# A change to a kernel

A Trainium2 kernel in raw Bass. Each change is traced through the code before it is run; then its result is given, and at the end why.

## The inputs

From the reference program:

~~~python
D_MODEL = 1024
BATCH = 1
SEQ = 256
DEPTH = 2
N_META = 16
D_FF = 2816
NORM_EPS = 1e-6
RET_HEADS = 4
RET_DK = 128
RET_DV = 128
RET_CHUNK = 128
GDN_HEADS = 4
GDN_DK = 128
GDN_DV = 128
GDN_CONV = 4
GDN_CHUNK = 64
GDN_QKV = 2 * GDN_HEADS * GDN_DK + GDN_HEADS * GDN_DV
SWA_HEADS = 8
SWA_KV_HEADS = 2
SWA_DH = 64
SWA_WINDOW = 128
SB_HEADS = 8
SB_DH = 64
ATT_BLOCK = 128
AB_WIDTHS = (RET_HEADS * RET_DK, RET_HEADS * RET_DK, RET_HEADS * RET_DV, RET_HEADS * RET_DV,
             GDN_QKV, GDN_HEADS * GDN_DV, GDN_HEADS, GDN_HEADS)
AB_IN = 2 * RET_HEADS * RET_DK + 2 * RET_HEADS * RET_DV + GDN_QKV + GDN_HEADS * GDN_DV + 2 * GDN_HEADS
AB_OUT = RET_HEADS * RET_DV + GDN_HEADS * GDN_DV
CD_WIDTHS = (SWA_HEADS * SWA_DH, SWA_KV_HEADS * SWA_DH, SWA_KV_HEADS * SWA_DH,
             SB_HEADS * SB_DH, SB_HEADS * SB_DH, SB_HEADS * SB_DH)
CD_IN = SWA_HEADS * SWA_DH + 2 * SWA_KV_HEADS * SWA_DH + 3 * SB_HEADS * SB_DH
_drawn_inputs = setup_inputs
def setup_inputs(seed: int = 0) -> dict:
    key = jax.random.key(seed)
    ks = jax.random.split(key, 16)
    f32 = jnp.float32
    n_even = (DEPTH + 1) // 2
    n_odd = DEPTH // 2
    def dense(k, shape, fan_in):
        return jax.random.normal(k, shape, f32) * fan_in ** -0.5
    x = jax.random.normal(ks[0], (BATCH, SEQ, D_MODEL), f32)
    meta_tokens = jax.random.normal(ks[1], (N_META, D_MODEL), f32)
    norm_gains = 1.0 + 0.01 * jax.random.normal(ks[2], (DEPTH, 6, D_MODEL), f32)
    ffn_w_gate = dense(ks[3], (DEPTH, 2, D_MODEL, D_FF), D_MODEL)
    ffn_w_up = dense(ks[4], (DEPTH, 2, D_MODEL, D_FF), D_MODEL)
    ffn_w_down = dense(ks[5], (DEPTH, 2, D_FF, D_MODEL), D_FF)
    ab_w_in = dense(ks[6], (n_even, D_MODEL, AB_IN), D_MODEL)
    ab_conv_w = dense(ks[7], (n_even, GDN_CONV, GDN_QKV), GDN_CONV)
    ab_a_log = jnp.log(jax.random.uniform(ks[8], (n_even, GDN_HEADS), f32, 1.0, 16.0))
    dt = jnp.exp(jax.random.uniform(ks[9], (n_even, GDN_HEADS), f32, math.log(1e-3), math.log(1e-1)))
    ab_dt_bias = dt + jnp.log(-jnp.expm1(-dt))
    ab_out_norm = 1.0 + 0.01 * jax.random.normal(ks[10], (n_even, GDN_DV), f32)
    ab_w_out = dense(ks[11], (n_even, AB_OUT, D_MODEL), AB_OUT)
    cd_w_in = dense(ks[12], (n_odd, D_MODEL, CD_IN), D_MODEL)
    cd_sinks = jax.random.normal(ks[13], (n_odd, SWA_HEADS), f32)
    cd_w_out = dense(ks[14], (n_odd, CD_OUT, D_MODEL), CD_OUT)
    return {"x": x, "meta_tokens": meta_tokens, "norm_gains": norm_gains,
            "ffn_w_gate": ffn_w_gate, "ffn_w_up": ffn_w_up, "ffn_w_down": ffn_w_down,
            "ab_w_in": ab_w_in, "ab_conv_w": ab_conv_w, "ab_a_log": ab_a_log, "ab_dt_bias": ab_dt_bias,
            "ab_out_norm": ab_out_norm, "ab_w_out": ab_w_out,
            "cd_w_in": cd_w_in, "cd_sinks": cd_sinks, "cd_w_out": cd_w_out}
def setup_inputs(seed=0):
    import zlib
    import numpy as np
    out = dict(_drawn_inputs(seed))
    spreads = {}
    factors = {'ab_out_norm': 8.0, 'cd_sinks': 8.0}
    for name, (base, spread) in spreads.items():
        noise = np.random.default_rng([zlib.crc32(name.encode()), seed]).standard_normal(out[name].shape)
        drawn = base * np.exp(spread * noise) if base else spread * noise
        out[name] = __import__('jax').numpy.asarray(drawn.astype(out[name].dtype))
    for name, factor in factors.items():
        out[name] = (out[name] * factor).astype(out[name].dtype)
    return out
~~~

## The kernel

This version passes the check below. Parts that the changes do not touch are left out, as marked.

~~~python
from contextlib import ExitStack
import concourse.bass as bass
from concourse import mybir
import numpy as np
F32 = mybir.dt.float32
F32R = mybir.dt.float32r
ALU = mybir.AluOpType
ACT = mybir.ActivationFunctionType
AX = mybir.AxisListType
P = 128
N_META = 16
SEQ = 256
T = N_META + SEQ
D = 1024
KD = D // P
FF = 2816
# ... lines 17 to 28 stand in the diff
EXP_SET = "natural_log_exp_and_others"
SILU_SET = "silu_and_others"
AB_IN = 4104
CD_IN = 2304
# ... lines 33 to 39 stand in the diff
N_MASKS = 8
UPPER, UPPER32, LOWER, LOWER32, DIAG16, MERGE = 0, 1, 2, 3, 4, 5
# ... lines 42 to 47 left out
AB_ROT, AB_V = range(0, 4), range(4, 6)
HS, DH = 8, 64
WINDOW = 128
NEG = -1e30
SB_TILES = [(0, 0), (P, P), (T - P, 2 * P)]
SBW = sum(T - q0 for _, q0 in SB_TILES)
# ... lines 54 to 85 left out
class Steps:
    def __init__(self, engine, sem):
        self.engine, self.sem, self.n, self.loop = engine, sem, 0, 0
    def done(self, ins):
        ins.then_inc(self.sem, 1)
        self.n += 1
        self.engine.wait_ge(self.sem, self.n + self.loop)
# ... lines 93 to 98 left out
def build(nc, a, c, out):
    ctx = ExitStack()
    place = [nc.sbuf_base + (-nc.sbuf_base) % 64]
    def at(name, shape, dtype, where):
        return nc.alloc_sbuf_tensor_at(name, shape, dtype, offset=where)
    def sb(name, free, dtype=F32, parts=P):
        size = 4
        for n in free:
            size *= n
        t = at(name, [parts, *free], dtype, place[0])
        place[0] += size + (-size) % 64
        return t
# ... lines 111 to 119 stand in the diff
        u_lo = sb("u_lo", [KD, T], F32R)
        ss = sb("ss", [T])
        lnv = sb("lnv", [T])
        rstd = sb("rstd", [2, T])
        ident = sb("ident", [P])
        ones = sb("ones", [P])
# ... lines 126 to 131 left out
        dt4 = sb("dt4", [HG])
        alog4 = sb("alog4", [HG])
        out_norm = sb("out_norm", [1])
# ... lines 135 to 141 stand in the diff
        hid_lo = at("hid_lo", [P, KF, T], F32R, arena + KF * T * 4)
        x_tok = at("x_tok", [P, 3, D], F32, arena)
        g_tok = at("g_tok", [12 * KD, P], F32, arena + 3 * D * 4)
# ... lines 145 to 147 left out
        place[0] = scratch
# ... lines 149 to 167 left out
        rot = sb("rot", [2, T])
        l2sq = sb("l2sq", [HG, T])
# ... lines 170 to 176 stand in the diff
        dT = sb("dT", [9, P])
        dN = sb("dN", [9, P])
# ... lines 179 to 184 left out
        S = sb("S", [HG, P])
# ... lines 186 to 190 left out
        place[0] = scratch
# ... lines 192 to 198 left out
        before = sb("before", [SBW])
        sinks8 = sb("sinks8", [2, HS])
        sinks2 = sb("sinks2", [2])
        cv_tok = sb("cv_tok", [3, P])
        sbv_tok = sb("sbv_tok", [3, HS * DH])
# ... lines 204 to 210 stand in the diff
        assert place[0] <= nc.sbuf_usable_end
        ps = ctx.enter_context(nc.psum_tensor("ps", [P, 8, BANK], F32))
        s_in = sem("inputs_loaded")
        s_const = sem("constants_loaded")
        s_ones = sem("ones_set")
        s_gT = sem("gains_transposed")
# ... lines 217 to 223 stand in the diff
        s_silu = sem("silu_ready")
        s_hid = sem("hidden_ready")
        s_prod = sem("hidden_product_ready")
        s_hhi = sem("hidden_hi_ready")
        s_gs = sem("gate_scaled")
        s_ytile = sem("last_output_tile_but_one")
        s_ysq0 = sem("first_tile_squared")
# ... lines 231 to 237 stand in the diff
        s_hsum = sem("h_squares_summed")
        s_pool = sem("pool_step")
        s_rstd = sem("rstd_ready")
# ... lines 241 to 243 left out
        s_dve = sem("dve_step")
# ... lines 245 to 362 left out
        subs, n, f = [], 0, 0
        for kind, layer in SUBLAYERS:
            subs.append((kind, n, layer, f))
            n += SIZES[kind]
            f += kind == "ffn"
        n_chunks = n
# ... lines 369 to 382 stand in the diff
            return slice(N_META if k >= len(subs) - 2 else 0, T)
        def rstd_two(slot, tok=slice(0, T)):
            return rstd[:, slot:slot + 1, tok].to_broadcast([P, 2, tok.stop - tok.start])
        def two(b, tok=slice(0, T)):
            return ps[:, b:b + 2, tok]
        def pair_banks(j):
            return 4 - 4 * (j % 2)
# ... lines 390 to 392 left out
        XB = 2
        @block.sync
        def _(sp):
            sp.dma_start(ident[:, :], c["c_ident"]).then_inc(s_const, 16)
            sp.dma_start(x_tok[:, 0, :], a["x"][0, 0:P, :]).then_inc(s_in, 16)
            sp.dma_start(x_tok[:, 1, :], a["x"][0, P:2 * P, :]).then_inc(s_in, 16)
            sp.dma_start(x_tok[0:N_META, 2, :], a["meta_tokens"]).then_inc(s_in, 16)
# ... lines 400 to 408 stand in the diff
                    wu = a["ffn_w_up"][layer, f % 2].rearrange("(k p) c -> p k c", p=P)
                    wd = a["ffn_w_down"][layer, f % 2].rearrange("(k p) c -> p k c", p=P)
                    with sp.Fori(0, NPAIR // 2) as i:
# ... lines 412 to 414 left out
                    if k == 0:
                        for dst, src in ((masks[:, :, :], c["c_masks"]), (swap[:, :], c["c_swap"]),
# ... lines 417 to 420 left out
                                         (alog4[:, :], a["ab_a_log"].to_broadcast([P, HG])),
                                         (out_norm[:, :], a["ab_out_norm"].rearrange("o p -> p o"))):
                            sp.dma_start(dst, src).then_inc(s_const, 16)
# ... lines 424 to 432 stand in the diff
                    for n, (what, m) in enumerate(AB_ROLE):
                        c0 = AB_FIRST[what] + m * CB
                        load(b + n, w_in[:, :, c0:c0 + CB])
                        if n == 4:
                            sp.wait_ge(s_used, NW + b + 1)
                            sp.wait_ge(s_hsum, k + 1)
                            sp.dma_start(rope[:, :, :], c["c_rope"]).then_inc(s_tab, 16)
                            sp.dma_start(decay[:, :, :], c["c_decay"]).then_inc(s_tab, 16)
# ... lines 441 to 443 left out
                if kind == "cd":
                    w_in = a["cd_w_in"][0].rearrange("(k p) c -> p k c", p=P)
                    w_out = a["cd_w_out"][0].rearrange("(k p) c -> p k c", p=P)
                    for n in range(CD_CHUNKS):
                        load(b + n, w_in[:, :, CD_ORDER[n] * CB:(CD_ORDER[n] + 1) * CB])
                        if n == 4:
# ... lines 450 to 454 left out
                            for h in range(4):
                                sp.dma_start(sinks2[h * TAIL:(h + 1) * TAIL, :],
                                             a["cd_sinks"][:, 2 * h:2 * h + 2].to_broadcast([TAIL, 2])).then_inc(s_cdtab, 16)
# ... lines 458 to 460 left out
            for g in range(2):
                cols = slice(g * BANK, (g + 1) * BANK)
                for t, copied in enumerate((s_oa, s_oc)):
                    sp.wait_ge(copied, g + 1)
                    sp.dma_start(out[0, t * P:(t + 1) * P, cols], o_tok[:, t, cols]).then_inc(s_out, 16)
            sp.wait_ge(s_out, 64)
        @block.gpsimd
# ... lines 468 to 490 stand in the diff
                    for t in (gq, gk, gv):
# ... lines 492 to 506 left out
                    pool.tensor_copy(small[:, 0, 0:HG].unsqueeze(2), eG[:, 4:8, P - 1:P]).then_inc(s_gdec, 1)
                if kind == "cd":
                    pool.wait_ge(s_used, NW + b + 1)
# ... lines 510 to 512 left out
                    for x in range(2):
# ... lines 514 to 529 stand in the diff
                g = gates[:, j % 2, :, ffn_tokens[f]]
                act.activation(g, g, ACT.Silu).then_inc(s_silu, 1)
            def hidden_hi(f, j, i=0):
                act.wait_ge(s_prod, 2 + NPAIR * f + j + 1 + i * 2)
                tok = ffn_tokens[f]
                act.activation(hid_hi[:, bass.ds(i * 4 + 2 * j, 2), tok], prod[:, j % 2, :, tok], ACT.Copy)\
                    .then_inc(s_hhi, 1)
            def y_block(k, i, n):
                q, layer, blk = NBLK * k + i, subs[k][2], block_at(subs[k][0], i)
                if q >= 2:
                    act.wait_ge(s_ss, q - 1)
                last, tok = i == NBLK - 1, out_tokens(k)
                if last:
                    act.wait_ge(s_ytile, k + 1)
                    act.activation(y_sq[:, q % 2, 0, tok], ps[:, 2 * blk, tok], ACT.Square).then_inc(s_ysq0, 1)
                    act.activation(yT[:, 2 * blk, tok], ps[:, 2 * blk, tok], ACT.Copy,
                                   scale=gain(layer, norm_of(k) + 1, 2 * blk))
                act.wait_ge(s_used, NW + n + 1)
                if last:
                    act.activation(y_sq[:, q % 2, 1, tok], ps[:, 2 * blk + 1, tok], ACT.Square).then_inc(s_ysq, 1)
                else:
                    act.activation(y_sq[:, q % 2, :, tok], two(2 * blk, tok), ACT.Square).then_inc(s_ysq, 1)
                for m in range(2 * blk + last, 2 * blk + 2):
                    act.activation(yT[:, m, tok], ps[:, m, tok], ACT.Copy, scale=gain(layer, norm_of(k) + 1, m))
            def inverse_root(slot, bank, log_scale, tok=slice(0, T)):
                step.done(act.activation(lnv[:, tok], ps[:, bank, tok], ACT.Ln, bias=EPS, scale=1.0 / D))
                act.activation(rstd[:, slot, tok], lnv[:, tok], ACT.Exp, bias=log_scale, scale=-0.5).then_inc(s_rstd, 1)
            def post_norm(k, kind):
# ... lines 558 to 570 stand in the diff
                act.wait_ge(s_m32, half + 1)
                if half == 0:
                    act.wait_ge(s_used, NW + subs[1][1] + AB_CHUNKS)
                m = slice(4 * (half % 2), 4 * (half % 2) + 4)
# ... lines 575 to 581 stand in the diff
                to = {"rg": rg, "gz": gz, "gq": gq, "gk": gk, "gv": gv}
                def l2_square(v, x, m, count):
                    act.wait_ge(s_csilu, (1, 2, 4)[v])
                    act.activation(l2sq[:, 0:count, :], x[:, m:m + count, 0:T], ACT.Square).then_inc(s_l2sq, 1)
# ... lines 586 to 666 left out
                for r in range(3):
                    for g, (lo_, hi_) in enumerate(GROUPS):
                        act.wait_ge(s_round, 3 * r + g + 1)
                        for z in range(2 if r < 2 else 1):
                            src = blocks(4 * g + z, lo_, hi_) if g < 2 else ps[:, 2, z * P:(z + 1) * P]
# ... lines 672 to 689 left out
            def cd(k, b):
# ... lines 691 to 724 left out
                for u in range(UNITS):
# ... lines 726 to 743 left out
                    src = ps[:, 6 + u % 2, :]
# ... lines 745 to 752 left out
                act.activation(u_hi[:, 0:4, :], yT[:, 0:4, :], ACT.Copy).then_inc(s_mhi, 1)
                stick_out(1)
                act.wait_ge(s_soc, 2)
                act.activation(u_hi[:, 4:8, :], yT[:, 4:8, :], ACT.Copy).then_inc(s_mhi, 1)
                out_projection(k, b + CD_CHUNKS)
            act.preload_act_table_set(EXP_SET)
            for g in range(2):
# ... lines 760 to 770 stand in the diff
                    silu(f, 0)
                    with act.Fori(0, (NPAIR - 3) // 2) as i:
                        for s in (1, 2):
                            hi(b + 2 * s + 1, i)
# ... lines 775 to 792 stand in the diff
                    cd(k, b)
                post_norm(k, kind)
            for g in range(2):
                act.wait_ge(s_oT, 2 * g + 1)
                act.activation(o_tok[:, 0, g * BANK:(g + 1) * BANK], ps[:, 2 + g, :], ACT.Copy).then_inc(s_oa, 1)
# ... lines 798 to 813 stand in the diff
                dve.wait_ge(s_used, NW + b + 2 * j + 1 + i * 4)
                dve.wait_ge(s_prod, NPAIR * f + j + 1 + i * 2)
                tok = ffn_tokens[f]
                dve.tensor_tensor(gates[:, j % 2, :, tok], two(pair_banks(j), tok), rstd_two(1, tok), ALU.mult)\
                    .then_inc(s_gs, 1)
            def product(b, f, j, i=0):
                dve.wait_ge(s_used, NW + b + 2 * j + 2 + i * 4)
                dve.wait_ge(s_silu, NPAIR * f + j + 1 + i * 2)
                dve.wait_ge(s_hid, NPAIR * f + j + 1 + i * 2)
                tok = ffn_tokens[f]
                to = prod[:, j % 2, :, tok]
                step.done(dve.tensor_tensor(to, gates[:, j % 2, :, tok], two(pair_banks(j) + 2, tok), ALU.mult))
                dve.tensor_tensor(to, to, rstd_two(1, tok), ALU.mult).then_inc(s_prod, 1)
            def hidden_lo(f, j, i=0):
                dve.wait_ge(s_hhi, NPAIR * f + j + 1 + i * 2)
                to, tok = bass.ds(i * 4 + 2 * j, 2), ffn_tokens[f]
                dve.tensor_tensor(hid_lo[:, to, tok], prod[:, j % 2, :, tok], hid_hi[:, to, tok].bitcast(F32), ALU.subtract)\
# ... lines 831 to 853 stand in the diff
                    dve.scalar_tensor_tensor(u_lo[:, m, :], hT[:, m, :], gain(layer, norm_of(k), m),
                                             u_hi[:, m, :].bitcast(F32), ALU.mult, ALU.subtract).then_inc(s_ulo, 1)
# ... lines 856 to 873 stand in the diff
                if q:
                    dve.wait_ge(s_conv, q)
                dve.wait_ge(s_used, NW + subs[1][1] + n + 1)
                dve.tensor_tensor(qraw[:, :, :], two(2 * (n % 2)), rstd_two(1), ALU.mult).then_inc(s_cx, 1)
# ... lines 878 to 883 left out
                for d in range(0 if own else 1, 4):
                    for m in range(2):
                        src = qraw[:, m, :]
# ... lines 887 to 894 left out
            def ab(k, b):
# ... lines 896 to 900 left out
                for st in range(AB_CHUNKS + 1):
# ... lines 902 to 963 left out
                    if 0 <= n < AB_CHUNKS and n not in AB_CONV:
                        what, m = AB_ROLE[n]
                        dst = qraw[:, :, :] if n in AB_ROT else {"rv": rv, "rg": rg, "gz": gz}[what][:, 2 * m:2 * m + 2, :]
# ... lines 967 to 1001 left out
                for g, (lo_, hi_) in enumerate(GROUPS):
                    src = blocks(4 + g, lo_, hi_) if g < 2 else ps[:, 7, 0:P].unsqueeze(1)
# ... lines 1004 to 1013 left out
                for g, (lo_, hi_) in enumerate(GROUPS):
                    src = blocks(g, lo_, hi_) if g < 2 else ps[:, 7, P:2 * P].unsqueeze(1)
# ... lines 1016 to 1025 left out
                for r in range(1, 4):
# ... lines 1027 to 1032 left out
                    for g, (lo_, hi_) in enumerate(GROUPS):
                        dve.wait_ge(s_round, 3 * r + g + 1)
                        src = [blocks(4 * g + 2 + z, lo_, hi_) if g < 2 else
# ... lines 1036 to 1075 left out
                for t, (c0, n) in enumerate(TOK):
                    src = blocks(t, 0, 4) if t < 2 else \
# ... lines 1078 to 1083 left out
            def cd(k, b):
# ... lines 1085 to 1122 left out
                for st in range(1, CD_CHUNKS + 1):
# ... lines 1124 to 1129 left out
                    bank = 2 * ((st - 1) % 2)
                    if c_ == 2:
                        for head in range(2):
                            src = slice(head * DH, (head + 1) * DH)
# ... lines 1134 to 1163 left out
            dve.tensor_copy(gains[:, :], ps[:, 0, 0:12 * KD]).then_inc(s_gains, 1)
# ... lines 1165 to 1167 left out
            for g in range(2):
                dve.wait_ge(s_xT, 3 * g + 3)
                for t, (n, c0) in ((0, (P, N_META)), (2, (N_META, 0))):
                    src = ps[:, XB + 2 * t + g, 0:4 * n].rearrange("p (m t) -> p m t", m=4)
# ... lines 1172 to 1179 stand in the diff
                    lo(b + 2)
                    dve.wait_ge(s_rstd, 2 * k + 1)
                    scale_gate(b, f, 0)
                    with dve.Fori(0, (NPAIR - 3) // 2) as i:
                        step.enter(i, 2)
                        for s in (1, 2):
                            lo(b + 2 * s + 1, i)
                            product(b, f, s - 1, i)
                            lo(b + 2 * s + 2, i)
# ... lines 1189 to 1209 stand in the diff
                    cd(k, b)
            make_input(len(subs), "none", 0)
# ... lines 1212 to 1214 left out
        @block.tensor
        def _(pe):
# ... lines 1217 to 1223 stand in the diff
                        wh, wl = w_hi[:, n % NW, w], w_lo[:, n % NW, w]
                        o = ps[:, bank + m, tok]
                        pe.matmul(o, wh, rhs_hi[:, kk, tok], start=first and kk == 0, stop=False)
                        pe.matmul(o, wh, rhs_lo[:, kk, tok], start=False, stop=False)
                        ins = pe.matmul(o, wl, rhs_hi[:, kk, tok], start=False, stop=last and kk == rows(n) - 1)
                    if final and m == 0:
                        ins.then_inc(s_ytile, 1)
# ... lines 1231 to 1256 stand in the diff
                tiles(b + 2 * j + 1, pair_banks(j) + 2, u_hi, u_lo, i, tok=ffn_tokens[f])
            def pre_norm_sum(k, kind):
                o = ps[:, sum_bank(kind), 0:T]
# ... lines 1260 to 1268 stand in the diff
                    wh, wl = w_hi[:, n % NW, w], w_lo[:, n % NW, w]
                    for w_, u_ in ((wh, u_hi), (wh, u_lo), (wl, u_hi)):
# ... lines 1271 to 1275 left out
            def ab(k, b):
# ... lines 1277 to 1287 left out
                for n in range(AB_CHUNKS):
                    if n >= 2:
                        if n - 2 in AB_CONV:
                            pe.wait_ge(s_cx, AB_CONV.index(n - 2) + 1)
# ... lines 1292 to 1298 stand in the diff
                    if n == 1:
                        pe.wait_ge(s_wba, 1)
                        pe.wait_ge(s_rstd, 2 * k + 1)
# ... lines 1302 to 1437 left out
                            ins = mm(ps[:, 4 * g + 3, c_], w1[:, q, :], XX[:, 1, q, :])
                        ins.then_inc(s_w2, 1)
# ... lines 1440 to 1446 stand in the diff
                    if t:
# ... lines 1448 to 1484 left out
                        ins = half_tile(n + i, 2 * block_at("ab", i), m, 1)
                    ins.then_inc(s_used, 1)
                for i in (2, 3):
                    tiles(n + i, 2 * block_at("ab", i), u_hi, u_lo, final=i == 3)
            def cd(k, b):
                def half(s):
# ... lines 1491 to 1521 left out
                def window_scores(u):
                    if u:
                        pe.wait_ge(s_wst, u)
                    for h in range(HS):
                        s_, t_ = h % 2, h // 2
                        q, kk = cq[half(s_), t_, :], kdup[half(s_), h // 4, :]
# ... lines 1528 to 1534 left out
                for n in range(CD_CHUNKS):
# ... lines 1536 to 1542 stand in the diff
                    if n in (2, 4):
# ... lines 1544 to 1546 left out
                pe.wait_ge(s_cdc, CD_CHUNKS)
# ... lines 1548 to 1558 left out
                for u in range(UNITS):
# ... lines 1560 to 1564 left out
                    for m in range(n):
                        src = unit_probs(u)[:, m, :]
# ... lines 1567 to 1596 left out
                n = b + CD_CHUNKS
                pe.wait_ge(s_wtc, UNITS)
# ... lines 1599 to 1605 stand in the diff
                            ins.then_inc(s_used, 1)
                for i in (2, 3):
                    tiles(n + i, 2 * block_at("cd", i), u_hi, u_lo, final=i == 3, tok=out_tokens(k))
            pe.wait_ge(s_const, 16)
            pe.wait_ge(s_in, 80)
            pe.transpose(ps[:, 0, 0:12 * KD], g_tok[:, :], ident[0:12 * KD, 0:12 * KD]).then_inc(s_gT, 1)
            pe.transpose(ps[:, 1, 0:4 * 12], cw_tok[:, :], ident[0:4 * 12, 0:4 * 12]).then_inc(s_cwT, 1)
            for g in range(2):
                for t, n in enumerate((P, P, N_META)):
                    for m in range(4):
                        src = x_tok[0:n, t, (4 * g + m) * P:(4 * g + m + 1) * P]
                        ins = pe.transpose(ps[:, XB + 2 * t + g, m * n:(m + 1) * n], src, ident[0:n, 0:n])
# ... lines 1618 to 1643 stand in the diff
                    cd(k, b)
# ... lines 1645 to 1651 stand in the diff
                    ins.then_inc(s_oT, 1)
# ... lines 1653 to 1665 left out
~~~

## The check

Each version is built for the chip and then run in the instruction-level simulator with its race detector on. The run must end, and the outputs must be finite and agree with the reference within bounds. A version can fail by a data race, a semaphore race, a deadlock, NaN or inf, wrong values, a read of memory that it has not written, or a refusal by the build. The simulator fills memory that was never written with NaN and refuses most reads of bytes that still belong to an earlier tile.

## Change 1, to the kernel above

~~~diff
--- before.py
+++ after.py
@@ -17,12 +17,13 @@
 KF = FF // P
 EPS = 1e-6
 CB = 256
-KH = KF // 2
-RAW = KH * CB
-NRAW = 4
-NW = 2
+RAW = KD * CB
+NW = 4
 NPAIR = FF // CB
 NBLK = D // CB
+THIRDS = ((0, 8), (8, 15), (15, 22))
+NT = len(THIRDS)
+NDOWN = NBLK * NT
 BANK = 512
 LN_HALF = float(np.log(0.5))
 LN_QSCALE = float(-0.5 * np.log(128.0))
@@ -33,7 +34,7 @@
 AB_CHUNKS = AB_IN // CB
 CD_CHUNKS = CD_IN // CB
 SUBLAYERS = [("ffn", 0), ("ab", 0), ("ffn", 0), ("ffn", 1), ("cd", 1), ("ffn", 1)]
-SIZES = {"ffn": 2 * NPAIR + 2 * NBLK, "ab": AB_CHUNKS + NBLK, "cd": CD_CHUNKS + NBLK}
+SIZES = {"ffn": 2 * NPAIR + NDOWN, "ab": AB_CHUNKS + NBLK, "cd": CD_CHUNKS + NBLK}
 HR = HG = 4
 TAIL = 32
 TP = 2 * P + TAIL
@@ -111,9 +112,10 @@
     def sem(name):
         return ctx.enter_context(nc.semaphore(name))
     with ctx:
-        raw = sb("raw", [NRAW, RAW])
+        ring = place[0]
+        raw = sb("raw", [NW, RAW])
+        w_lo = at("w_lo", [P, NW, RAW], F32R, ring)
         w_hi = sb("w_hi", [NW, RAW], F32R)
-        w_lo = sb("w_lo", [NW, RAW], F32R)
         hT = sb("hT", [KD, T])
         yT = sb("yT", [KD, T])
         u_hi = sb("u_hi", [KD, T], F32R)
@@ -135,7 +137,7 @@
         scratch = place[0]
         gates = sb("gates", [2, 2, T])
         prod = sb("prod", [2, 2, T])
-        y_sq = sb("y_sq", [2, 2, T])
+        y_sq = at("y_sq", [P, 2, 2, T], F32, scratch)
         h_sq = sb("h_sq", [KD // 2, 2, T])
         arena = place[0]
         hid_hi = at("hid_hi", [P, KF, T], F32R, arena)
@@ -170,7 +172,7 @@
         rv_tok = sb("rv_tok", [3, HR * P])
         attn = sb("attn", [HR, T + T - P + 16])
         ret = sb("ret", [HR, T])
-        l2r = raw[:, :, KD * CB:KD * CB + T]
+        l2r = sb("l2r", [HG, T])
         assert place[0] <= nc.sbuf_usable_end
         place[0] = gdn_place
         dmat = sb("dmat", [9, P])
@@ -204,7 +206,7 @@
         probs = sb("probs", [2, 4 * TP])
         probsT = sb("probsT", [8, P])
         wmx = sb("wmx", [2, 4, 8])
-        zs = [sb("zs", [4, SBW]), raw[:, :, KD * CB:KD * CB + SBW]]
+        zs = [sb("zs_0", [4, SBW]), sb("zs_1", [4, SBW])]
         lb = [sb("lb_0", [4, SBW]), sb("lb_1", [4, SBW])]
         lm = [sb("lm", [4, SBW]),
               yT[:, :, :].rearrange("p m t -> p (m t)")[:, 0:4 * SBW].rearrange("p (h c) -> p h c", c=SBW)]
@@ -217,7 +219,7 @@
         s_gains = sem("gains_ready")
         s_xT = sem("input_transposed")
         s_xc = sem("input_middle_copied")
-        s_raw = [sem(f"raw_loaded_{i}") for i in range(NRAW)]
+        s_raw = [sem(f"raw_loaded_{i}") for i in range(NW)]
         s_hi = sem("hi_split")
         s_lo = sem("lo_split")
         s_used = sem("chunk_used")
@@ -231,7 +233,6 @@
         s_ysq = sem("y_squared")
         s_ss = sem("y_squares_added")
         s_ysum = sem("y_sum_ready")
-        s_yr = sem("y_groups_scaled")
         s_h = sem("h_group_ready")
         s_hsq = sem("h_squared")
         s_hadd = sem("h_squares_added")
@@ -369,14 +370,17 @@
         def rows(n):
             for kind, b, _, _ in subs:
                 if b <= n < b + SIZES[kind]:
-                    return KH if kind == "ffn" and n - b >= 2 * NPAIR else KD
+                    if kind == "ffn" and n - b >= 2 * NPAIR:
+                        k0, k1 = THIRDS[(n - b - 2 * NPAIR) % NT]
+                        return k1 - k0
+                    return KD
         def gain(layer, s, m):
             g = (layer * 6 + s) * KD + m
             return gains[:, g:g + 1]
         def norm_of(k):
             return 2 * (k % 3)
         def sum_bank(kind):
-            return {"ffn": 1, "ab": 6, "cd": 7}[kind]
+            return {"ffn": 3, "ab": 6, "cd": 7}[kind]
         def tokens(k):
             return slice(N_META if k == len(subs) - 1 else 0, T)
         def out_tokens(k):
@@ -400,9 +404,9 @@
             sp.dma_start(cw_tok[:, :], a["ab_conv_w"][0].rearrange("k (m p) -> (k m) p", p=P)).then_inc(s_in, 16)
             sp.dma_start(g_tok[:, :], a["norm_gains"].rearrange("l s (m p) -> (l s m) p", p=P)).then_inc(s_in, 16)
             def load(n, src, i=0):
-                sp.wait_ge(s_lo, n + 1 + i * NRAW)
-                dst = raw[:, n % NRAW, 0:rows(n) * CB].rearrange("p (k c) -> p k c", c=CB)
-                sp.dma_start(dst, src).then_inc(s_raw[n % NRAW], 16)
+                sp.wait_ge(s_used, n + 1 + i * NW)
+                dst = raw[:, n % NW, 0:rows(n) * CB].rearrange("p (k c) -> p k c", c=CB)
+                sp.dma_start(dst, src).then_inc(s_raw[n % NW], 16)
             for k, (kind, b, layer, f) in enumerate(subs):
                 if kind == "ffn":
                     wg = a["ffn_w_gate"][layer, f % 2].rearrange("(k p) c -> p k c", p=P)
@@ -424,9 +428,8 @@
                     load(b + 2 * NPAIR - 2, wg[:, :, FF - CB:FF])
                     load(b + 2 * NPAIR - 1, wu[:, :, FF - CB:FF])
                     for blk in range(NBLK):
-                        for half in range(2):
-                            load(b + 2 * NPAIR + 2 * blk + half,
-                                 wd[:, half * KH:(half + 1) * KH, blk * CB:(blk + 1) * CB])
+                        for t, (k0, k1) in enumerate(THIRDS):
+                            load(b + 2 * NPAIR + NT * blk + t, wd[:, k0:k1, blk * CB:(blk + 1) * CB])
                 if kind == "ab":
                     w_in = a["ab_w_in"][0].rearrange("(k p) c -> p k c", p=P)
                     w_out = a["ab_w_out"][0].rearrange("(k p) c -> p k c", p=P)
@@ -468,23 +471,7 @@
         def _(pool):
             step = Steps(pool, s_pool)
             pool.memset(ones[:, :], 1.0).then_inc(s_ones, 1)
-            def scale_y(k):
-                pool.wait_ge(s_rstd, 2 * k)
-                for g in (2, 3):
-                    m, tok = slice(2 * g, 2 * g + 2), out_tokens(k - 1)
-                    pool.tensor_tensor(yT[:, m, tok], yT[:, m, tok], rstd_two(0, tok), ALU.mult).then_inc(s_yr, 1)
             for k, (kind, b, _, _) in enumerate(subs):
-                if k:
-                    scale_y(k)
-                pool.wait_ge(s_lo, NRAW + b + 1)
-                pool.wait_ge(s_hi, b + 2)
-                cols = slice(0, KD * CB)
-                pool.tensor_tensor(w_lo[:, (b + 1) % NW, cols], raw[:, (b + 1) % NRAW, cols],
-                                   w_hi[:, (b + 1) % NW, cols].bitcast(F32), ALU.subtract).then_inc(s_lo, 1)
-                for g in range(1, KD // 2):
-                    pool.wait_ge(s_hsq, KD // 2 * k + g + 1)
-                    step.done(pool.tensor_tensor(h_sq[:, 0, :, :], h_sq[:, 0, :, :], h_sq[:, g, :, :], ALU.add))
-                pool.tensor_tensor(h_sq[:, 0, 0, :], h_sq[:, 0, 0, :], h_sq[:, 0, 1, :], ALU.add).then_inc(s_hadd, 1)
                 if kind == "ab":
                     pool.wait_ge(s_used, NW + b + 1)
                     pool.wait_ge(s_hsum, k + 1)
@@ -514,16 +501,15 @@
                         pool.wait_ge(s_ae, x + 1)
                         pool.tensor_tensor(zs[x][:, :, :], zs[x][:, :, :],
                                            before[:, :].unsqueeze(1).to_broadcast([P, 4, SBW]), ALU.mult).then_inc(s_am, 1)
-            scale_y(len(subs))
         @block.scalar
         def _(act):
             step = Steps(act, s_act)
             def hi(n, i=0):
                 if n >= n_chunks:
                     return
-                act.wait_ge(s_raw[n % NRAW], 16 * (n // NRAW + 1) + i * 16)
-                act.wait_ge(s_used, n + 1 + i * 4)
-                act.activation(w_hi[:, n % NW, 0:rows(n) * CB], raw[:, n % NRAW, 0:rows(n) * CB], ACT.Copy)\
+                act.wait_ge(s_raw[n % NW], 16 * (n // NW + 1) + i * 16)
+                act.wait_ge(s_used, n + 1 + i * NW)
+                act.activation(w_hi[:, n % NW, 0:rows(n) * CB], raw[:, n % NW, 0:rows(n) * CB], ACT.Copy)\
                     .then_inc(s_hi, 1)
             def silu(f, j, i=0):
                 act.wait_ge(s_gs, NPAIR * f + j + 1 + i * 2)
@@ -558,13 +544,19 @@
                 act.wait_ge(s_ysum, k + 1)
                 inverse_root(0, 0, LN_HALF if kind == "ffn" else 0.0, out_tokens(k))
             def pre_norm(k, kind, layer, b):
+                def square(g):
+                    act.activation(h_sq[:, g, :, :], hT[:, 2 * g:2 * g + 2, :], ACT.Square).then_inc(s_hsq, 1)
                 for g in range(KD // 2):
-                    act.wait_ge(s_h, KD // 2 * k + g + 1)
                     for m in (2 * g, 2 * g + 1):
+                        act.wait_ge(s_h, KD * k + m + 1)
                         act.activation(u_hi[:, m, :], hT[:, m, :], ACT.Copy, scale=gain(layer, norm_of(k), m))\
                             .then_inc(s_uhi, 1)
-                    act.activation(h_sq[:, g, :, :], hT[:, 2 * g:2 * g + 2, :], ACT.Square).then_inc(s_hsq, 1)
-                hi(b + 2)
+                    if g == 1:
+                        hi(b + 2)
+                    if g >= 2:
+                        square(g - 2)
+                square(2)
+                square(3)
                 act.wait_ge(s_hsum, k + 1)
                 inverse_root(1, sum_bank(kind), 0.0)
             def split_hi(half):
@@ -575,7 +567,7 @@
                 act.activation(u_hi[:, m, :], yT[:, m, :], ACT.Copy).then_inc(s_mhi, 1)
             def out_projection(k, b):
                 for blk in range(NBLK):
-                    hi(b + blk + 2) if blk < 3 else None
+                    hi(b + blk + 2)
                     y_block(k, blk, b + blk)
             def ab(k, b):
                 act.preload_act_table_set(SILU_SET)
@@ -760,11 +752,9 @@
                 act.wait_ge(s_xT, 3 * g + 2)
                 act.activation(hT[:, 4 * g:4 * g + 4, N_META + P:N_META + 2 * P],
                                ps[:, XB + 2 + g, :].rearrange("p (m t) -> p m t", m=4), ACT.Copy).then_inc(s_xc, 1)
-                if g == 0:
-                    hi(0)
+                hi(g)
             act.wait_ge(s_gains, 1)
             for k, (kind, b, layer, f) in enumerate(subs):
-                hi(b + 1)
                 pre_norm(k, kind, layer, b)
                 if kind == "ffn":
                     act.preload_act_table_set(SILU_SET)
@@ -775,18 +765,19 @@
                             hi(b + 2 * s + 2, i)
                             hidden_hi(f, s - 1, i)
                             silu(f, s, i)
-                    for s in range(NPAIR - 2, NPAIR + NBLK):
+                    for s in range(NPAIR - 2, NPAIR):
                         hi(b + 2 * s + 1)
-                        if s == NPAIR:
-                            hidden_hi(f, s - 1)
-                            act.preload_act_table_set(EXP_SET)
-                        if s > NPAIR:
-                            y_block(k, s - NPAIR - 1, b + 2 * s - 1)
                         hi(b + 2 * s + 2)
-                        if s < NPAIR:
-                            hidden_hi(f, s - 1)
-                            silu(f, s)
-                    y_block(k, NBLK - 1, b + SIZES[kind] - 1)
+                        hidden_hi(f, s - 1)
+                        silu(f, s)
+                    hi(b + 2 * NPAIR + 1)
+                    hidden_hi(f, NPAIR - 1)
+                    act.preload_act_table_set(EXP_SET)
+                    for blk in range(NBLK):
+                        n = b + 2 * NPAIR + NT * blk
+                        for t in range(NT):
+                            hi(n + t + 2)
+                        y_block(k, blk, n + NT - 1)
                 elif kind == "ab":
                     ab(k, b)
                 else:
@@ -798,16 +789,13 @@
         @block.vector
         def _(dve):
             step = Steps(dve, s_dve)
-            dve.sem_inc(s_lo, NRAW)
             dve.sem_inc(s_hid, 2)
             dve.sem_inc(s_prod, 2)
             def lo(n, i=0):
                 if n >= n_chunks:
                     return
-                if n in [b + 2 for _, b, _, _ in subs]:
-                    dve.wait_ge(s_lo, NRAW + n)
-                dve.wait_ge(s_hi, n + 1 + i * 4)
-                src, dst = raw[:, n % NRAW, 0:rows(n) * CB], w_lo[:, n % NW, 0:rows(n) * CB]
+                dve.wait_ge(s_hi, n + 1 + i * NW)
+                src, dst = raw[:, n % NW, 0:rows(n) * CB], w_lo[:, n % NW, 0:rows(n) * CB]
                 dve.tensor_tensor(dst, src, w_hi[:, n % NW, 0:rows(n) * CB].bitcast(F32), ALU.subtract)\
                     .then_inc(s_lo, 1)
             def scale_gate(b, f, j, i=0):
@@ -831,23 +819,24 @@
                     .then_inc(s_hid, 1)
             def add_squares(k, blk):
                 q, tok = NBLK * k + blk, out_tokens(k)
-                dve.wait_ge(s_ysq0, k + 1) if blk == NBLK - 1 else dve.wait_ge(s_ysq, q + 1)
+                last = blk == NBLK - 1
+                dve.wait_ge(s_ysq0, k + 1) if last else dve.wait_ge(s_ysq, q + 1)
                 if blk == 0:
                     if k:
                         dve.wait_ge(s_ysum, k)
                     dve.tensor_tensor(ss[:, tok], y_sq[:, q % 2, 0, tok], y_sq[:, q % 2, 1, tok], ALU.add).then_inc(s_ss, 1)
-                else:
-                    dve.wait_ge(s_ss, q)
-                    step.done(dve.tensor_tensor(ss[:, tok], ss[:, tok], y_sq[:, q % 2, 0, tok], ALU.add))
-                    dve.wait_ge(s_ysq, q + 1)
-                    dve.tensor_tensor(ss[:, tok], ss[:, tok], y_sq[:, q % 2, 1, tok], ALU.add).then_inc(s_ss, 1)
-            def update_h(k, g):
-                m, tok = slice(2 * g, 2 * g + 2), out_tokens(k - 1)
-                if g < 2:
-                    step.done(dve.tensor_tensor(yT[:, m, tok], yT[:, m, tok], rstd_two(0, tok), ALU.mult))
-                else:
-                    dve.wait_ge(s_yr, 2 * k - 3 + g)
-                dve.tensor_tensor(hT[:, m, tok], hT[:, m, tok], yT[:, m, tok], ALU.add).then_inc(s_h, 1)
+                    return
+                dve.wait_ge(s_ss, q)
+                ins = dve.tensor_tensor(ss[:, tok], ss[:, tok], y_sq[:, q % 2, 0, tok], ALU.add)
+                if not last:
+                    step.done(ins)
+                    ins = dve.tensor_tensor(ss[:, tok], ss[:, tok], y_sq[:, q % 2, 1, tok], ALU.add)
+                ins.then_inc(s_ss, 1)
+            def update_h(k, m0, m1):
+                m, tok = slice(m0, m1), out_tokens(k - 1)
+                r = rstd[:, 0:1, tok].to_broadcast([P, m1 - m0, tok.stop - tok.start])
+                step.done(dve.tensor_tensor(yT[:, m, tok], yT[:, m, tok], r, ALU.mult))
+                dve.tensor_tensor(hT[:, m, tok], hT[:, m, tok], yT[:, m, tok], ALU.add).then_inc(s_h, m1 - m0)
             def input_lo(k, layer, g):
                 for m in (2 * g, 2 * g + 1):
                     dve.wait_ge(s_uhi, KD * k + m + 1)
@@ -856,18 +845,26 @@
             def make_input(k, kind, layer):
                 if k:
                     dve.wait_ge(s_rstd, 2 * k)
-                for g in range(KD // 2 + 1):
-                    if k and g < KD // 2:
-                        update_h(k, g)
-                    if g and k < len(subs):
-                        input_lo(k, layer, g - 1)
+                    update_h(k, 0, 1)
+                    update_h(k, 1, 2)
+                for g in range(KD // 2):
+                    if k and g + 1 < KD // 2:
+                        update_h(k, 2 * g + 2, 2 * g + 4)
+                    if k < len(subs):
+                        input_lo(k, layer, g)
+                if k == len(subs):
+                    return
+                for g in range(1, KD // 2):
+                    dve.wait_ge(s_hsq, KD // 2 * k + g + 1)
+                    step.done(dve.tensor_tensor(h_sq[:, 0, :, :], h_sq[:, 0, :, :], h_sq[:, g, :, :], ALU.add))
+                dve.tensor_tensor(h_sq[:, 0, 0, :], h_sq[:, 0, 0, :], h_sq[:, 0, 1, :], ALU.add).then_inc(s_hadd, 1)
             def split_lo(half):
                 dve.wait_ge(s_mhi, half + 1)
                 m = slice(4 * (half % 2), 4 * (half % 2) + 4)
                 dve.tensor_tensor(u_lo[:, m, :], yT[:, m, :], u_hi[:, m, :].bitcast(F32), ALU.subtract).then_inc(s_mlo, 1)
             def out_projection(k, b):
                 for blk in range(NBLK):
-                    lo(b + blk + 2) if blk < 3 else None
+                    lo(b + blk + 2)
                     add_squares(k, blk)
             def conv(n):
                 q, (what, half) = AB_CONV.index(n), AB_ROLE[n]
@@ -1172,8 +1169,8 @@
                     if t:
                         dve.wait_ge(s_xc, g + 1)
                     ins = dve.tensor_copy(hT[:, 4 * g:4 * g + 4, c0:c0 + n], src)
-                ins.then_inc(s_h, 2)
-            lo(0)
+                ins.then_inc(s_h, 4)
+                lo(g)
             for k, (kind, b, layer, f) in enumerate(subs):
                 make_input(k, kind, layer)
                 if kind == "ffn":
@@ -1189,21 +1186,19 @@
                             scale_gate(b, f, s, i)
                             hidden_lo(f, s - 1, i)
                     step.leave(2, (NPAIR - 3) // 2)
-                    for s in range(NPAIR - 2, NPAIR + NBLK):
-                        if s == NPAIR:
-                            product(b, f, s - 1)
+                    for s in range(NPAIR - 2, NPAIR):
                         lo(b + 2 * s + 1)
-                        if s < NPAIR:
-                            product(b, f, s - 1)
-                        if s > NPAIR:
-                            add_squares(k, s - NPAIR - 1)
-                        if s == NPAIR:
-                            hidden_lo(f, s - 1)
+                        product(b, f, s - 1)
                         lo(b + 2 * s + 2)
-                        if s < NPAIR:
-                            scale_gate(b, f, s)
-                            hidden_lo(f, s - 1)
-                    add_squares(k, NBLK - 1)
+                        scale_gate(b, f, s)
+                        hidden_lo(f, s - 1)
+                    product(b, f, NPAIR - 1)
+                    lo(b + 2 * NPAIR + 1)
+                    hidden_lo(f, NPAIR - 1)
+                    for blk in range(NBLK):
+                        for t in range(NT):
+                            lo(b + 2 * NPAIR + NT * blk + t + 2)
+                        add_squares(k, blk)
                 elif kind == "ab":
                     ab(k, b)
                 else:
@@ -1217,7 +1212,7 @@
             pe.sem_inc(s_used, NW)
             def tiles(n, bank, rhs_hi, rhs_lo, i=0, first=True, last=True, final=False, between=None,
                       tok=slice(0, T)):
-                pe.wait_ge(s_lo, NRAW + n + 1 + i * 4)
+                pe.wait_ge(s_lo, n + 1 + i * 4)
                 for m in range(2):
                     for kk in range(rows(n)):
                         w = slice(kk * CB + m * P, kk * CB + m * P + P)
@@ -1231,26 +1226,28 @@
                     if between and m == 0:
                         between()
                 ins.then_inc(s_used, 1)
-            def first_tiles(k, n, bank):
-                pe.wait_ge(s_lo, NRAW + n + 1)
+            def first_tiles(k, n, bank, count):
+                for z in range(count):
+                    pe.wait_ge(s_lo, n + z + 1)
+                tok = tokens(k)
                 for g in range(KD // 2 + 1):
                     for lo_pass, g_ in ((False, g), (True, g - 1)):
                         if not 0 <= g_ < KD // 2:
                             continue
                         for kk in (2 * g_, 2 * g_ + 1):
                             pe.wait_ge(s_ulo if lo_pass else s_uhi, KD * k + kk + 1)
-                            for m in range(2):
-                                w = slice(kk * CB + m * P, kk * CB + m * P + P)
-                                wh, wl = w_hi[:, n % NW, w], w_lo[:, n % NW, w]
-                                tok = tokens(k)
-                                o = ps[:, bank + m, tok]
-                                if lo_pass:
-                                    ins = pe.matmul(o, wh, u_lo[:, kk, tok], start=False, stop=kk == KD - 1,
-                                                    skip_group_check=True)
-                                else:
-                                    pe.matmul(o, wh, u_hi[:, kk, tok], start=kk == 0, stop=False, skip_group_check=True)
-                                    pe.matmul(o, wl, u_hi[:, kk, tok], start=False, stop=False, skip_group_check=True)
-                ins.then_inc(s_used, 1)
+                            for z in range(count):
+                                for m in range(2):
+                                    w = slice(kk * CB + m * P, kk * CB + m * P + P)
+                                    wh, wl = w_hi[:, (n + z) % NW, w], w_lo[:, (n + z) % NW, w]
+                                    o = ps[:, bank + 2 * z + m, tok]
+                                    if lo_pass:
+                                        ins = pe.matmul(o, wh, u_lo[:, kk, tok], start=False, stop=kk == KD - 1,
+                                                        skip_group_check=True)
+                                    else:
+                                        pe.matmul(o, wh, u_hi[:, kk, tok], start=kk == 0, stop=False, skip_group_check=True)
+                                        pe.matmul(o, wl, u_hi[:, kk, tok], start=False, stop=False, skip_group_check=True)
+                ins.then_inc(s_used, count)
             def pair(b, f, j, i=0):
                 pe.wait_ge(s_prod, NPAIR * f + j + 1 + i * 2)
                 tiles(b + 2 * j, pair_banks(j), u_hi, u_lo, i, tok=ffn_tokens[f])
@@ -1260,9 +1257,11 @@
                 pe.wait_ge(s_hadd, k + 1)
                 pe.matmul(o, ones[:, :], h_sq[:, 0, 0, :], start=True, stop=True).then_inc(s_hsum, 1)
             def post_norm_sum(k):
+                tok = out_tokens(k)
                 pe.wait_ge(s_ss, NBLK * (k + 1))
-                tok = out_tokens(k)
-                pe.matmul(ps[:, 0, tok], ones[:, :], ss[:, tok], start=True, stop=True).then_inc(s_ysum, 1)
+                pe.matmul(ps[:, 0, tok], ones[:, :], ss[:, tok], start=True, stop=False)
+                pe.wait_ge(s_ysq, NBLK * (k + 1))
+                pe.matmul(ps[:, 0, tok], ones[:, :], y_sq[:, 1, 1, tok], start=False, stop=True).then_inc(s_ysum, 1)
             def half_tile(n, bank, m, half, tok=slice(0, T)):
                 for kk in range(4 * half, 4 * half + 4):
                     w = slice(kk * CB + m * P, kk * CB + m * P + P)
@@ -1292,7 +1291,7 @@
                         else:
                             pe.wait_ge(s_evac, n - 1 - sum(x < n - 2 for x in AB_CONV))
                     if n == 0:
-                        first_tiles(k, b, 0)
+                        first_tiles(k, b, 0, 1)
                     else:
                         tiles(b + n, 2 * (n % 2), u_hi, u_lo,
                               between=(lambda: pre_norm_sum(k, "ab")) if n == 1 else None)
@@ -1440,7 +1439,7 @@
                 pe.wait_ge(s_T, 6)
                 pe.wait_ge(s_gdec, 1)
                 def retention_half(i, m):
-                    pe.wait_ge(s_lo, NRAW + b + AB_CHUNKS + i + 1)
+                    pe.wait_ge(s_lo, b + AB_CHUNKS + i + 1)
                     pe.wait_ge(s_mlo, 1)
                     half_tile(b + AB_CHUNKS + i, 2 * block_at("ab", i), m, 0)
                 for t, (lo_, hi_) in enumerate(GROUPS):
@@ -1536,7 +1535,7 @@
                     if n >= 2:
                         pe.wait_ge(s_cdc, n - 1)
                     if n == 0:
-                        first_tiles(k, b, 0)
+                        first_tiles(k, b, 0, 1)
                     else:
                         tiles(b + n, 2 * (n % 2), u_hi, u_lo,
                               between=(lambda: pre_norm_sum(k, "cd")) if n == 1 else None)
@@ -1599,7 +1598,7 @@
                 for half_ in range(2):
                     pe.wait_ge(s_mlo, 3 + half_)
                     for i in range(2):
-                        pe.wait_ge(s_lo, NRAW + n + i + 1)
+                        pe.wait_ge(s_lo, n + i + 1)
                         for m in range(2):
                             ins = half_tile(n + i, 2 * block_at("cd", i), m, half_, out_tokens(k))
                         if half_:
@@ -1618,26 +1617,27 @@
                     ins.then_inc(s_xT, 1)
             pe.wait_ge(s_ones, 1)
             pe.wait_ge(s_cwc, 1)
-            pe.wait_ge(s_h, KD // 2)
+            pe.wait_ge(s_h, KD)
             for k, (kind, b, layer, f) in enumerate(subs):
                 if kind == "ffn":
                     pe.wait_ge(s_prod, NPAIR * f + 1)
-                    first_tiles(k, b, pair_banks(0))
-                    tiles(b + 1, pair_banks(0) + 2, u_hi, u_lo, between=lambda: pre_norm_sum(k, kind),
-                          tok=tokens(k))
+                    first_tiles(k, b, pair_banks(0), 2)
+                    pe.wait_ge(s_prod, NPAIR * f + 2)
+                    tiles(b + 2, pair_banks(1), u_hi, u_lo, between=lambda: pre_norm_sum(k, kind), tok=tokens(k))
                     pe.wait_ge(s_rstd, 2 * k + 1)
-                    with pe.Fori(0, (NPAIR - 3) // 2) as i:
-                        pair(b, f, 1, i)
-                        pair(b, f, 2, i)
+                    tiles(b + 3, pair_banks(1) + 2, u_hi, u_lo, tok=tokens(k))
+                    pair(b, f, 2)
+                    with pe.Fori(0, (NPAIR - 5) // 2) as i:
+                        pair(b, f, 3, i)
+                        pair(b, f, 4, i)
                     pair(b, f, NPAIR - 2)
                     pair(b, f, NPAIR - 1)
                     for blk in range(NBLK):
-                        for half in range(2):
-                            pe.wait_ge(s_prod, 2 + NPAIR * f + NPAIR - 1 + (blk > 0))
-                            pe.wait_ge(s_hid, 2 + NPAIR * f + (NPAIR if half else (KH + 1) // 2))
-                            h = slice(half * KH, (half + 1) * KH)
-                            tiles(b + 2 * NPAIR + 2 * blk + half, 2 * blk, hid_hi[:, h, :], hid_lo[:, h, :],
-                                  first=half == 0, last=half == 1, final=blk == NBLK - 1 and half == 1, tok=tokens(k))
+                        pe.wait_ge(s_prod, 2 + NPAIR * f + NPAIR - 1 + (blk > 0))
+                        for t, (k0, k1) in enumerate(THIRDS):
+                            pe.wait_ge(s_hid, 2 + NPAIR * f + (k1 + 1) // 2)
+                            tiles(b + 2 * NPAIR + NT * blk + t, 2 * blk, hid_hi[:, k0:k1, :], hid_lo[:, k0:k1, :],
+                                  first=t == 0, last=t == NT - 1, final=blk == NBLK - 1 and t == NT - 1, tok=tokens(k))
                 elif kind == "ab":
                     ab(k, b)
                 else:
@@ -1645,7 +1645,7 @@
                 post_norm_sum(k)
             for g in range(2):
                 for t in range(2):
-                    pe.wait_ge(s_h, KD // 2 * len(subs) + 2 * g + 2)
+                    pe.wait_ge(s_h, KD * len(subs) + 4 * g + 4)
                     for m in range(4):
                         src = hT[:, 4 * g + m, N_META + t * P:N_META + (t + 1) * P]
                         ins = pe.transpose(ps[:, 2 + 2 * t + g, m * P:(m + 1) * P], src, ident[:, :])
~~~

### Trace

1. Hunks in order.
 - Constants: `RAW = KD * CB` (2048), `NW = 4`, `THIRDS` of 8, 7, 7 rows, `NDOWN` 12; `SIZES["ffn"]` becomes 34.
 - Buffers: `w_lo` is laid over `raw`; `y_sq` over `gates`; `l2r` and `zs_1` get their own bytes; `h_sq` and `arena` move down 4352 bytes relative to `scratch`.
 - `sum_bank("ffn")` goes 1 to 3. `s_yr` goes. `load` waits on `s_used`.
 - Pool loses `scale_y`, one `w_lo` split and the `h_sq` adds; DVE takes them.
 - ACT: `hi` order, squares two groups late, `s_h` counted per column.
 - DVE: `lo` order, `add_squares` leaves out the last half, `update_h` by ranges.
 - PE: `first_tiles` takes `count`, `post_norm_sum` has two matmuls, the FFN loop starts at pair 3, down tiles come in thirds.

2. Space. The ring was 45056 + 22528 + 22528 = 90112 bytes per partition. It is now 32768 + 32768 = 65536, so 24576 are freed. `SBW` is 272+144+16 = 432, so `zs_1` adds 6912 and `l2r` adds 4352. Every region ends lower than before. `y_sq` needs 2·2·272·4 = 4352, exactly the size of `gates`.

3. Can a load overwrite `w_lo` in use? `load` waits `s_used >= n + 1`; `pe.sem_inc(s_used, NW)` gives 4, so chunk 4 needs 5, which means chunk 0 is consumed. PE consumed it after `s_lo`, which followed `s_hi`, so ACT's read and DVE's in-place write are also over. `lo` waits `s_hi >= n+1` before writing over `raw`; each element is read and written at the same address with the same shape. In loops one trip is four chunks, so the slot is constant, `s_raw` grows by 16 and `s_used` by 4. This closes.

4. Is every chunk split once and in order? FFN on DVE: `lo(b+2)`; four trips of b+3..b+6 reach b+18; s = 9 and 10 give b+19..b+22; then b+23; the block loop gives 22+3·blk+t+2, which is b+24 to b+35. The next `b` is b+34, so its first two chunks are ready. `hi` follows the same list, with `hi(b+2)` in `pre_norm`. `out_projection` gives offsets 2..5 past its four chunks, again ending at next b + 1. The start has `lo(g)` and `hi(g)` for 0 and 1. Since Pool no longer increments `s_lo`, the count has one source. The middle calls in `ab` and `cd` are left out and the diff leaves them alone.

5. Does the FFN head block? PE: `first_tiles` uses chunks b and b+1 into banks 4..7, then `tiles(b+2)` into 0 and 1. The latter needs `lo(b+2)`, after `make_input`, whose `s_hsq` waits need `square(0..3)`. ACT reaches those after `hi(b+2)`, which needs only chunk b-2 used. `pre_norm_sum` runs between the halves of b+2, giving `s_hsum`, then `s_rstd`. PE waits `2 * k + 1` before b+3. DVE does `scale_gate(0)` with b used, ACT `silu(0)` and `hi(b+3)`, DVE `lo(b+3)`. No cycle.

6. Bank 3 holds the sum, and `tiles(b+3, pair_banks(1) + 2)` writes banks 2 and 3. `s_rstd` comes from the Exp after the Ln that reads bank 3, so the PE wait closes this. Bank 0, holding the earlier post-norm sum, is rewritten by b+2 only after DVE had `s_rstd >= 2k` and issued `lo(b+2)`.

7. Loop trips. `pair(2)` waits for 11f+3, product 0 with the initial 2, freeing banks 4..7. `Fori(0, 3)` gives pairs 3..8, then 9 and 10. `hi(b+8)` in trip 1 needs chunk b+4, the gate tile of pair 2, which needs product 0 and `lo(b+4)`, both earlier. In general `hi(b+2s+2)` needs pair s-1's gate tile, which needs product s-3. At s = 10, `hi(b+22)` needs b+18 (pair 9 gate), product 7. This holds.

8. Down part. `hi(b+26)` precedes `y_block(0)` and needs chunk b+22. That tile needs ten products (`2+11f+10`) and hidden pairs 0..3: `(8 + 1) // 2 = 4`. The others need 8 and 11. `hidden_lo(10)` is before `lo(b+24)` on DVE, and its ACT partner is before `hi(b+24)`. Last, `hi(b+35)` needs b+31, whose split is earlier. Blocks 1 to 3 wait for all eleven products before writing banks 2..7. No hang.

9. Does `y_sq` destroy live gates? Product 10 reads `gates[:, 0]`; ACT's `hidden_hi(10)` waits for its `s_prod` before any `y_block`. Slot 1 was read by product 9, earlier. In the other direction, PE reads `y_sq[:, 1, 1]`, then `s_ysum`, ACT, `s_rstd`, and DVE waits before `scale_gate`. In `ab` and `cd` the first `y_block` wait is for an output chunk, whose matmuls need both halves of the mixer output; the tensors at `scratch` are left out, so their last reads cannot be named.

10. Square sum. The last q is 4k+3, so its slot is 1. DVE adds blocks 0..2 and half 0 of block 3; PE adds `y_sq[:, 1, 1, tok]` with `start=False` onto bank 0 after `s_ysq >= 4(k+1)`. The total is complete. `ss` is not rewritten before `s_ysum`.

11. The first sum matmul now waits only `s_ss`, hence `s_ysq0`. Could ACT still be reading bank 0? After `s_ysq0`, ACT copies `ps[:, 2 * blk]` and later reads bank 2·blk+1. For FFN the last tiles are at `2 * blk` = 6, so banks 6 and 7. For `ab` and `cd` it depends on `block_at(kind, 3)`, which is left out; only a value of 0 would collide. This stays an open risk, not a finding.

12. Residual update. `s_h` rises 4+4 at the start, then 1+1+2+2+2 = 8 each time. ACT waits `KD * k + m + 1`; the end waits are 52 and 56, and the total is 56. `step.done` orders the `yT` product before the add. `input_lo` waits for `s_uhi`, itself after `s_h`. The `h_sq` adds each wait for their square and for the step before. All operands are SBUF, legal on VectorE.

13. New bytes for `l2r` lie after `ret`, and `place[0] = scratch` lets later tensors fall there. The writers and readers are left out, so a clash cannot be shown. `zs_1` is keyed like `zs_0`.

14. Weighing. Counts, slots, banks and waits close everywhere in print. The riskiest new access is the in-place `w_lo` over `raw`, closed by `sp.wait_ge(s_used, n + 1 + i * NW)` and the `s_hi` wait. What remains is the earlier bank 0 write and the aliasing in `ab`, neither shown to fail. The forecast is a pass.

Verdict before the run: it passes the check (chance of passing: 80 in 100).

### Result

The version passed the check. It also gave the right result on a Trainium2 chip.

## Why change 1 passed

A near version failed with a data race:

~~~text
RaceCondition: Single-core race (core 0)
WRITE(hT_52) without proper synchronization with prior op READ(hT_52) which is PE instruction #8551, but this WRITE is only synchronized with PE instructions through #8550.
Prior Instruction I-10808 :  PE Matmult wait:S[h_group_ready]>=26 out=[dt.float32@ps_set+1024:[[4096, 128], [1, 128]]] in=[dt.float32@ident_59_set:[[128, 128], [1, 128]], dt.float32@hT_52_set+16:[[2176, 128], [1, 128]]] start_tensor_calc=True stop_tensor_calc=True is_transpose=True tile_size=(128, 128) tile_position=(0, 0) 
[cut]
~~~

From that version to this one:

~~~diff
--- before.py
+++ after.py
@@ -1646,5 +1646,5 @@
             for g in range(2):
                 for t in range(2):
-                    pe.wait_ge(s_h, KD // 2 * len(subs) + 2 * g + 2)
+                    pe.wait_ge(s_h, KD * len(subs) + 4 * g + 4)
                     for m in range(4):
                         src = hT[:, 4 * g + m, N_META + t * P:N_META + (t + 1) * P]
~~~

The change raises what `s_h` counts, and every wait on it has to follow. The start gives 4 + 4 = 8 through `ins.then_inc(s_h, 4)`. Each later `make_input` adds 1 + 1 + 2 + 2 + 2 = 8 through `.then_inc(s_h, m1 - m0)`. The six residual updates end at 56, and 48 is reached before the last one.

The final transposes read `hT` after that last update. `pe.wait_ge(s_h, KD * len(subs) + 4 * g + 4)` asks for 52 at g = 0, when columns 0 to 3 are written, and 56 at g = 1, when all eight are.

The near version kept `KD // 2 * len(subs) + 2 * g + 2`, which gives 26 and 28. Both are already met at 48, so nothing made the PE transposes wait for the last `update_h`. Its message shows this: the reader is a PE transpose with `wait:S[h_group_ready]>=26` that writes `ps_set+1024`, which is bank 2, so g = 0, t = 0. The write to `hT_52` is not ordered with it. The message cuts off the writer; the read at `hT_52_set+16` touches column 0 alone, so the last `update_h(k, 0, 1)` is likely.

The rule comes from the code's counts and the message: a wait must be above the count reached before the producing write.

The trace in hindsight. Step 12 decided it: 8 at the start, 8 per update, end waits 52 and 56, total 56. That is the line whose older form raced in the near version, though the step did not work out that 26 would already be met at 48. Steps 4, 9, 11 and 13 rested partly on left-out lines: the middle `hi` and `lo` calls, the tensors at `scratch`, `block_at(kind, 3)`, and the users of `l2r`. The pass settles for this build that these raise no fault in the simulator, and the chip run gave the right result.

To carry over. When a change alters how much a semaphore is raised per update, recompute every wait on it, the final output's included, against the value already reached before the write it guards.
